# A change to a kernel

A Trainium2 kernel in Tile. Each change is traced through the code before it is run; then its result is given, and at the end why.

## The inputs

From the reference program:

~~~python
D_MODEL = 1024
BATCH = 1
SEQ = 256
DEPTH = 2
F32 = jnp.float32
GRID_W = 64
CTX_LEN = 256
EPS = 1e-6
LRU_WIDTH = D_MODEL // 2
LRU_BLOCKS = 8
LRU_BLOCK = LRU_WIDTH // LRU_BLOCKS
LRU_C = 8.0
CONV_W = 4
CONV_PAD = (2, 1)
GLA_HEADS = 4
GLA_DK = 64
GLA_DV = 128
GLA_KEY = GLA_HEADS * GLA_DK
GLA_VAL = GLA_HEADS * GLA_DV
GLA_RANK = 16
GLA_TAU = 16.0
GLA_CHUNK = 64
MIX_WIDTH = LRU_WIDTH + GLA_VAL
EVEN_SPLITS = (LRU_WIDTH, LRU_WIDTH, GLA_KEY, GLA_KEY, GLA_VAL, GLA_VAL, GLA_RANK, GLA_RANK)
EVEN_IN = sum(EVEN_SPLITS)
ATT_HEADS = 8
KV_HEADS = 2
Q_PER_KV = ATT_HEADS // KV_HEADS
HEAD_DIM = 128
ROPE_THETA = 10000.0
Q_BLOCK = 128
QKV_SPLITS = (ATT_HEADS * HEAD_DIM, KV_HEADS * HEAD_DIM, KV_HEADS * HEAD_DIM)
QKV_WIDTH = sum(QKV_SPLITS)
N_GROUPS = 4
EXPERTS_PER_GROUP = 4
N_EXPERTS = N_GROUPS * EXPERTS_PER_GROUP
EXPERT_HIDDEN = 512
TOP_K = 2
kernel_name = "hybrid_rglru_gla_gqa_hmoe_dit"
~~~

The reference program's inputs, by name, type and shape:

~~~text
x: float32 [1, 256, 1024]
c: float32 [1, 1024]
ctx: float32 [1, 256, 1024]
c_ctx: float32 [1024]
norm1: float32 [2, 1024]
norm2: float32 [2, 1024]
w_ada: float32 [2, 1024, 6144]
b_ada: float32 [2, 6144]
ev_w_in: float32 [1, 1024, 2592]
ev_conv_w: float32 [1, 4, 512]
ev_conv_b: float32 [1, 512]
ev_lru_wa: float32 [1, 2, 8, 64, 64]
ev_lru_ba: float32 [1, 2, 512]
ev_lru_wi: float32 [1, 2, 8, 64, 64]
ev_lru_bi: float32 [1, 2, 512]
ev_lru_lam: float32 [1, 2, 512]
ev_gla_wg: float32 [1, 2, 16, 256]
ev_gla_bg: float32 [1, 2, 256]
ev_gla_norm: float32 [1, 128]
ev_w_out: float32 [1, 1024, 1024]
od_w_qkv: float32 [1, 1024, 1536]
od_q_norm: float32 [1, 128]
od_k_norm: float32 [1, 128]
od_w_o: float32 [1, 1024, 1024]
moe_wg: float32 [2, 1024, 4]
moe_bg: float32 [2, 4]
moe_we: float32 [2, 1024, 16]
moe_be: float32 [2, 16]
moe_w1: float32 [2, 16, 1024, 512]
moe_w3: float32 [2, 16, 1024, 512]
moe_w2: float32 [2, 16, 512, 1024]
~~~

## The kernel

This version passes the check below. Parts that the changes do not touch are left out, as marked.

~~~python
from contextlib import ExitStack
import numpy as np
import concourse.bass as bass
import concourse.tile as tile
from concourse import mybir
from concourse._compat import with_exitstack
from concourse.masks import make_identity
F32 = mybir.dt.float32
F32R = mybir.dt.float32r
BF16 = mybir.dt.bfloat16
I32 = mybir.dt.int32
AF = mybir.ActivationFunctionType
ALU = mybir.AluOpType
AX = mybir.AxisListType
PSUM = bass.MemoryType.PSUM
DRAM = bass.MemoryType.DRAM
P = 128
D = 1024
KD = D // P
NTOK = 512
EPS = 1e-6
NE = 16
FAR = 16384.0
HEADS = 4
CH = 64
GELU_C = 0.7978845608028654
ADA_PER = 3
N_TMP0 = 27
N_TMP1 = 22
N_ACC = 4
N_RAW = 5
N_SPLIT = 4
@with_exitstack
def backbone(ctx, tc, I, out, dbg=None):
    nc = tc.nc
    act, dve, pool, pe, sp = nc.scalar, nc.vector, nc.gpsimd, nc.tensor, nc.sync
    const = ctx.enter_context(tc.tile_pool(name="const", bufs=1))
    rt = ctx.enter_context(tc.tile_pool(name="rt", bufs=1))
    raw_p = ctx.enter_context(tc.tile_pool(name="raw", bufs=N_RAW))
    split_p = ctx.enter_context(tc.tile_pool(name="split", bufs=N_SPLIT))
    acc_p = ctx.enter_context(tc.tile_pool(name="acc", bufs=N_ACC, space=PSUM))
    aux_p = ctx.enter_context(tc.tile_pool(name="aux", bufs=3, space=PSUM))
    ada_p = ctx.enter_context(tc.tile_pool(name="ada", bufs=1, space=PSUM))
    dram = ctx.enter_context(tc.tile_pool(name="dram", bufs=1, space=DRAM))
    def D_(name, ap):
        if dbg is not None:
            dbg(name, ap)
    def acc():
        return acc_p.tile([P, 512], F32, tag="acc", name="acc")
    def aux():
        return aux_p.tile([P, 512], F32, tag="aux", name="aux")
    order, where = [], {}
    slots = [(raw_p, "raw")] * N_RAW
    def plan(key, src):
        where[key] = len(order)
        order.append((key, src))
    def plan_unit(name, w, b):
        for h in range(2):
            plan((name, b, h), w[b, :, h * 2048:(h + 1) * 2048])
    def ada_src(l, j, k):
        return I["w_ada"][l].rearrange("(p k) n -> p k n", k=KD)[:, k, j * 2048:(j + 1) * 2048]
    loaded = {}
    state = {"next": 0, "turn": 0}
    def feed(key):
        i = where[key]
        while state["next"] < min(len(order), i + len(slots)):
            k, src = order[state["next"]]
            pl, tag = slots[state["turn"] % len(slots)]
            r = pl.tile([P, 2048], F32, tag=tag, name="raw")
            sp.dma_start(r, src)
            loaded[k] = r
            state["next"] += 1
            state["turn"] += 1
        return loaded.pop(key)
# ... lines 75 to 90 left out
    def w13(n, l, e, h):
        w = I[("w1", "w3")[n]][l, e].rearrange("(p k) n -> p (k n)", k=KD)
        plan((n, l, e, h), w[:, h * 2048:(h + 1) * 2048])
    def w2_(l, e, h):
        w = I["w2"][l, e].rearrange("(p k) n -> p (k n)", k=4)
        plan((2, l, e, h), w[:, h * 2048:(h + 1) * 2048])
# ... lines 97 to 116 left out
    ident = const.tile([P, P], F32, name="ident")
    make_identity(nc, ident)
    cT = const.tile([P, KD, 32], F32, name="cT")
    pool.memset(cT, 0.0)
    cv = const.tile([P, KD, 2], F32, name="cv")
    sp.dma_start(cv, I["cvec"])
    ce = const.tile([P, KD, 2], F32, name="ce")
    act.activation(ce, cv, AF.Exp, scale=-1.0)
    dve.tensor_scalar(ce, ce, 1.0, None, op0=ALU.add)
    dve.reciprocal(ce, ce)
    dve.tensor_tensor(cT[:, :, 0:2], cv, ce, op=ALU.mult)
    half_neg = const.tile([P, 16], F32, name="half_neg")
    pool.memset(half_neg, -0.5)
    def rsqrt(dst, ssum, n, scale):
        v = const.tile([P, n], F32, tag="rs_v", name="rs_v", bufs=4)
        t = const.tile([P, n], F32, tag="rs_t", name="rs_t", bufs=4)
        dve.tensor_scalar(v, ssum, scale, EPS, op0=ALU.mult, op1=ALU.add)
        pool.tensor_tensor(dst, v, half_neg[:, 0:n], op=ALU.pow)
        dve.tensor_tensor(t, dst, dst, op=ALU.mult)
        dve.scalar_tensor_tensor(t, t, -0.5, v, op0=ALU.mult, op1=ALU.mult)
        dve.scalar_tensor_tensor(dst, t, 1.5, dst, op0=ALU.add, op1=ALU.mult)
    mods = {}
    ada_ps = {}
    def ada_step(l, j, k):
        if k == 0:
            ada_ps["ps"] = ada_p.tile([P, 512], F32, tag="ada", name="ada")
            m = const.tile([P, 512], F32, tag="mod", name=f"mod{l}{j}", bufs=5)
            pool.memset(m, 0.0)
            for i in range(2):
                pool.dma_start(m.rearrange("(c r) n -> c r n", r=32)[:, i, :], I["b_ada"][l, j])
            mods[l, j] = m
        ps, m = ada_ps["ps"], mods[l, j]
        r = feed(("ada", l, j, k))
        for c in range(4):
            pe.matmul(ps[32 * c:32 * c + 32, :], cT[:, k, :], r[:, c * 512:(c + 1) * 512],
                      start=(k == 0), stop=(k == KD - 1))
        if k == KD - 1:
            dve.tensor_tensor(m, ps, m, op=ALU.add)
    ada_todo = [(l, j, k) for l in range(2) for j in range(3) for k in range(KD)]
    def ada_go(n):
        for _ in range(min(n, len(ada_todo))):
            ada_step(*ada_todo.pop(0))
    n1c = const.tile([P, 2, KD], F32, name="n1c")
    def ada_cols(l):
        ps = aux()
        for q in range(4):
            pe.transpose(ps[:, q * P:(q + 1) * P], mods[l, 0][:, q * P:(q + 1) * P], ident)
        v = ps.rearrange("p (q c r) -> p q c r", q=4, c=4)
        A1 = const.tile([P, KD, 2], F32, name=f"A1{l}")
        B1 = const.tile([P, KD, 2], F32, name=f"B1{l}")
        for h in range(2):
            n = n1c[:, l, 4 * h:4 * h + 4].unsqueeze(2).to_broadcast([P, 4, 2])
            dve.scalar_tensor_tensor(A1[:, 4 * h:4 * h + 4, :], v[:, :, 2 + h, 0:2], 1.0, n,
                                     op0=ALU.add, op1=ALU.mult)
            dve.tensor_copy(B1[:, 4 * h:4 * h + 4, :], v[:, :, h, 0:2])
        return A1, B1
    def rows(alloc, i, m, c):
        if i:
            t = alloc("modc")
            for cc in (c, c + 1):
                pool.dma_start(t[32 * cc:32 * cc + 1, :], m[32 * cc + i:32 * cc + i + 1, :])
            m = t
        out_ = []
        for h in range(2):
            b = alloc("row")
            pool.partition_broadcast(b, m[32 * (c + h):32 * (c + h) + 1, :])
            out_.append(b)
        return out_
    def scale2(alloc, l):
        n2 = alloc("n2")[0:64, :]
        pool.dma_start(n2, I["n2rows"][l])
        dve.scalar_tensor_tensor(n2, mods[l, 2][0:64, :], 1.0, n2, op0=ALU.add, op1=ALU.mult)
        return n2
    def split(src, on_act=True):
        hi = split_p.tile([P, 1024], F32R, tag="hi", name="whi")
        lo = split_p.tile([P, 1024], F32R, tag="lo", name="wlo")
        with tc.high_priority():
            if on_act:
                act.activation(hi, src, AF.Copy)
            else:
                dve.tensor_copy(hi, src)
            dve.tensor_tensor(lo, src, hi.bitcast(F32), op=ALU.subtract)
        return hi, lo
    def mm3(ps, a, b, first, last):
        pe.matmul(ps, a[0], b[0], start=first, stop=False)
        pe.matmul(ps, a[0], b[1], start=False, stop=False)
        pe.matmul(ps, a[1], b[0], start=False, stop=last)
    def unit_cols(name, b, hT, done, tokens_still, tiles=range(4), halves=(0, 1), after=None, on_act=True):
        hh, hl = hT
        pss = {m: acc() for m in tiles}
        for n, h in enumerate(halves):
            raw = feed((name, b, h))
            for q in range(2):
                wh, wl = split(raw[:, q * 1024:(q + 1) * 1024], on_act)
                for m in tiles:
                    for kk in range(2):
                        k = 4 * h + 2 * q + kk
                        first, last = n + q + kk == 0, n + q + kk == 3
                        tok = slice(m * P, (m + 1) * P)
                        if tokens_still:
                            w = [x[:, kk * 512:(kk + 1) * 512] for x in (wh, wl)]
                            mm3(pss[m], (hh[:, k, tok], hl[:, k, tok]), w, first, last)
                        else:
                            w = [x[:, kk * 512 + m * P:kk * 512 + (m + 1) * P] for x in (wh, wl)]
                            mm3(pss[m], w, (hh[:, k, :], hl[:, k, :]), first, last)
                    if n + q == 2:
                        done(m, pss[m])
            if after:
                after()
    xres = const.tile([P, 4, D], F32, name="xres")
    def norm_T(l, hp, tmp):
        ss = const.tile([P, 4], F32, name=f"ss1{l}")
        rs = const.tile([P, 4], F32, name=f"rs1{l}")
        hhi = hp.tile([P, KD, NTOK], F32R, tag="hhi", name="hhi")
        hlo = hp.tile([P, KD, NTOK], F32R, tag="hlo", name="hlo")
        for t in range(4):
            jk = split_p.tile([P, D], F32R, tag="hi", name="jk")
            act.activation(jk, xres[:, t, :], AF.Square, accum_out=ss[:, t:t + 1])
            rsqrt(rs[:, t:t + 1], ss[:, t:t + 1], 1, 1.0 / D)
        xn = []
        for t in range(4):
            x = xres[:, t, :] if l == 0 else hp.tile([P, D], F32, tag="x4", name=f"xn{t}", bufs=4)
            dve.tensor_scalar(x, xres[:, t, :], rs[:, t:t + 1], None, op0=ALU.mult)
            xn.append(x)
        if l == 0:
            ada_go(KD)
        A1, B1 = ada_cols(l)
        for k in range(KD):
            ps = aux()
            for t in range(4):
                pe.transpose(ps[:, t * P:(t + 1) * P], xn[t][:, k * P:(k + 1) * P], ident)
            xt = tmp("xt")
            act.activation(xt, ps, AF.Copy)
            for i, sl in ((1, slice(0, 256)), (0, slice(256, 512))):
                dve.tensor_scalar(xt[:, sl], xt[:, sl], A1[:, k, i:i + 1], B1[:, k, i:i + 1],
                                  op0=ALU.mult, op1=ALU.add)
            act.activation(hhi[:, k, :], xt, AF.Copy)
            dve.tensor_tensor(hlo[:, k, :], xt, hhi[:, k, :].bitcast(F32), op=ALU.subtract)
        return hhi, hlo
    rwt = rt.tile([P, 2, KD, 32], F32, name="rwt")
    rbt = rt.tile([P, 2, 20], F32, name="rbt")
    summer = rt.tile([P, 32], F32, name="summer")
    pri = rt.tile([P, 4], F32, name="pri")
    tri = rt.tile([P, 2, P], BF16, name="tri")
    iota = rt.tile([P, P], F32, name="iota")
    tid = rt.tile([P, 4], F32, name="tid")
    def load_router():
        pool.dma_start(rwt, I["rw"])
        pool.dma_start(rbt, I["rb"])
        pool.dma_start(summer, I["summer"])
        pool.dma_start(pri, I["pri"])
        pool.dma_start(iota, I["iota"])
        pool.dma_start(tid, I["tid"])
        pool.memset(tri, 1.0)
        pool.affine_select(tri[:, 0, :], tri[:, 0, :], pattern=[[1, P]], compare_op=ALU.is_gt, fill=0.0,
                           base=0, channel_multiplier=-1)
    h2d = {l: dram.tile([(4, 2)[l] * P, D], F32, name=f"h2d{l}") for l in range(2)}
    yd = {l: dram.tile([2 * (4, 2)[l] * P, D], F32, name=f"yd{l}") for l in range(2)}
    class Route:
        pass
    def route(l, NT, hp, tmp, stream, h2_of):
        R = Route()
        t0, NTK = 4 - NT, NT * P
        def st(name, *shape):
            return rt.tile([P, NT, *shape], F32, tag=name, name=name)
        n2 = scale2(tmp, l)
        A2, B2 = {}, {}
        pl = aux()
        for t in range(NT):
            i = stream(t)
            if i not in A2:
                A2[i] = rows(tmp, i, n2, 0)
                B2[i] = rows(tmp, i, mods[l, 1], 2)
        R.h2 = []
        for t in range(NT):
            i = stream(t)
            x = xres[:, t0 + t, :]
            ss, rs = (rt.tile([P, 1], F32, tag=f"r2{n}{t}", name="r2") for n in range(2))
            jk = split_p.tile([P, D], F32R, tag="hi", name="jk")
            act.activation(jk, x, AF.Square, accum_out=ss)
            rsqrt(rs, ss, 1, 1.0 / D)
            h2 = h2_of(t)
            R.h2.append(h2)
            hv = h2.rearrange("q (k p) -> q p k", k=KD)
            for n in range(2):
                a = tmp("xa2")
                dve.scalar_tensor_tensor(a, x[:, n * 512:(n + 1) * 512], rs, A2[i][n], op0=ALU.mult, op1=ALU.mult)
                dve.tensor_tensor(hv[:, n * 64:(n + 1) * 64, :], a.rearrange("q (p k) -> q p k", k=KD),
                                  B2[i][n].rearrange("q (p k) -> q p k", k=KD), op=ALU.add)
            if l == 0:
                sp.dma_start(h2d[l][t * P:(t + 1) * P, :], h2)
            for hf in range(2):
                ps = aux()
                for kk in range(4):
                    k = 4 * hf + kk
                    pe.transpose(ps[:, kk * P:(kk + 1) * P], h2[:, k * P:(k + 1) * P], ident)
                hT = tmp("h2T")
                act.activation(hT, ps, AF.Copy)
                for kk in range(4):
# ... lines 316 to 326 left out
        def bc(a, n=4):
            return a.to_broadcast([P, NT, n])
        def first_max(x, nm):
            m, eq, km, oh = st(nm + "m", 1), st(nm + "e", 4), st(nm + "k", 1), st(nm + "o", 4)
            dve.tensor_reduce(m, x, axis=AX.X, op=ALU.max)
            dve.tensor_tensor(eq, x, bc(m), op=ALU.is_equal)
            dve.tensor_tensor(eq, eq, pri3, op=ALU.mult)
            dve.tensor_reduce(km, eq, axis=AX.X, op=ALU.max)
            dve.tensor_tensor(oh, pri3, bc(km), op=ALU.is_equal)
            return m, oh
# ... lines 337 to 348 left out
        M = [st(f"M{k}", 4, 4) for k in range(2)]
# ... lines 350 to 353 left out
        M = [m.rearrange("p t g e -> p t (g e)") for m in M]
        Mb = rt.tile([P, NT, NE], BF16, tag="Mb", name="Mb")
# ... lines 356 to 372 left out
        cnt = rt.tile([P, 1], F32, tag="cnt", name="cnt")
        R.cnt = rt.tile([P, 1], I32, tag="cnti", name="cnti")
        dve.tensor_reduce(cnt, pp[:, 64:64 + NE], axis=AX.X, op=ALU.max)
        dve.tensor_copy(R.cnt, cnt)
        def prepare():
# ... lines 378 to 380 left out
            for k in range(2):
                dve.tensor_tensor(tp_, M[k], pos, op=ALU.mult)
                dve.tensor_reduce(R.pk[k], tp_, axis=AX.X, op=ALU.add)
                v = rt.tile([P, NT, 3, NE], F32, tag=f"vals{k}", name=f"vals{k}")
                row = rt.tile([P, NT], F32, tag=f"dst{k}", name=f"dst{k}")
# ... lines 386 to 389 left out
        def tables(base, nm, alloc):
# ... lines 391 to 397 left out
            w = rt.tile([P, NE], F32, tag=nm + "w", name=nm + "w")
            ix = rt.tile([P, 2 * NE], I32, tag=nm + "i", name=nm + "i")
            far = rt.tile([P, 2 * NE], F32, tag=nm + "f", name=nm + "f")
# ... lines 401 to 407 left out
    def gather(l, dst, idx):
        n = h2d[l].shape[0]
        pool.indirect_dma_start(out=dst, out_offset=None, in_=h2d[l],
                                in_offset=bass.IndirectOffsetOnAxis(ap=idx, axis=0),
                                bounds_check=n - 1, oob_is_err=False)
    def scatter(l, idx, src):
        n = yd[l].shape[0]
        pool.indirect_dma_start(out=yd[l], out_offset=bass.IndirectOffsetOnAxis(ap=idx, axis=0),
                                in_=src, in_offset=None, bounds_check=n - 1, oob_is_err=False)
    def spare(l, wk, d4, e, jx, jw):
        ci = wk.tile([P, 2], I32, tag="ci", name="ci")
        cw = wk.tile([P, 1], F32, tag="cw", name="cw")
# ... lines 420 to 432 left out
        he = wk.tile([P, 4, P], F32, tag="he", name="hev")
        for m in range(4):
# ... lines 435 to 442 left out
            sl = wk.tile([P, 512], F32, tag="sl", name="slv")
            act.activation(sl[:, 0:P], ps[:, 0:P], AF.Silu)
            dve.tensor_tensor(he[:, m, :], sl[:, 0:P], ps[:, P:2 * P], op=ALU.mult)
        ps = aux()
        for k in range(4):
            pe.transpose(ps[:, k * P:(k + 1) * P], he[:, k, :], ident)
        hT = wk.tile([P, 512], F32, tag="sl", name="hTv")
        act.activation(hT, ps, AF.Copy)
        y = d4("yv")
        for m in range(4):
            wt = d4("wv")
            src = I["w2"][l, bass.ds(e, 1)].rearrange("o (k p) n -> (o p) k n", p=P)
            sp.dma_start(wt.rearrange("p (k n) -> p k n", k=4), src[:, :, m * 256:(m + 1) * 256])
            ps = aux()
            for k in range(4):
                pe.matmul(ps[:, 0:256], hT[:, k * P:(k + 1) * P], wt[:, k * 256:(k + 1) * 256],
                          start=(k == 0), stop=(k == 3))
            act.activation(y[:, m * 256:(m + 1) * 256], ps[:, 0:256], AF.Copy, scale=cw)
        scatter(l, ci[:, 1:2], y)
    for t in range(4):
        src = I["ctx"] if t < 2 else I["x"]
        sp.dma_start(xres[:, t, :], src[(t % 2) * P:(t % 2 + 1) * P, :])
    pa = ExitStack()
    hp = pa.enter_context(tc.tile_pool(name="hp", bufs=1))
    tp = pa.enter_context(tc.tile_pool(name="tp", bufs=N_TMP0))
    def tmp(name="t"):
        return tp.tile([P, 512], F32, tag="t", name=name)
    pool.dma_start(n1c, I["n1c"])
    pcol = const.tile([P, 4, 12], F32, name="pcol")
    pool.dma_start(pcol, I["pcol"])
    bd = {}
    for d in range(2):
        for g in range(2):
            bd[g, d] = tmp(f"bd{g}{d}")
            pool.dma_start(bd[g, d], I["bd"][g, d])
    hT = norm_T(0, hp, tmp)
    hb = const.tile([P, 4, 4], F32, name="hb")
    dve.tensor_scalar(hb, pcol[:, :, 5:9], 0.5, None, op0=ALU.mult)
    lam = pcol[:, :, 9:11]
    sp4, nsp4, e_, w_, w2s, s_ = (const.tile([P, 4, 2], F32, name=f"lam{n}") for n in range(6))
    act.activation(e_, lam, AF.Abs)
# ... lines 484 to 498 left out
    xa = hp.tile([P, 4, 518], F32, tag="xa", name="xa")
    for o in (0, 1, 258, 259, 260, 517):
        pool.memset(xa[:, :, o:o + 1], 0.0)
    def take_xa(m, ps):
        v = xa[:, m, :].rearrange("p (s n) -> p s n", s=2)
        act.activation(v[:, :, 2:258], ps.rearrange("p (s n) -> p s n", s=2), AF.Copy)
        um = tmp(f"u{m}")
        u3 = um.rearrange("p (s n) -> p s n", s=2)
        dve.tensor_scalar(u3, v[:, :, 0:256], pcol[:, m, 0:1], pcol[:, m, 4:5], op0=ALU.mult, op1=ALU.add)
        for j in range(1, 4):
            dve.scalar_tensor_tensor(u3, v[:, :, j:j + 256], pcol[:, m, j:j + 1], u3,
                                     op0=ALU.mult, op1=ALU.add)
        u[m] = um
    def lru(d):
        A, B, Q = {}, {}, {}
        for m in range(4):
            blk = slice(m * P, (m + 1) * P)
            pr, pi = aux(), aux()
            pe.matmul(pr, bd[0, d][:, blk], u[m], start=True, stop=True)
            pe.matmul(pi, bd[1, d][:, blk], u[m], start=True, stop=True)
            th, a, b, q = tmp("th"), tmp("a"), tmp("b"), tmp("q")
            act.activation(th, pr, AF.Tanh, scale=0.5, bias=hb[:, m, d:d + 1])
            act.activation(b, pi, AF.Tanh, scale=0.5, bias=hb[:, m, 2 + d:3 + d])
            act.activation(a, th, AF.Exp, scale=nsp4[:, m, d:d + 1], bias=nsp4[:, m, d:d + 1])
            act.activation(th, th, AF.Tanh, scale=sp4[:, m, d:d + 1], bias=sp4[:, m, d:d + 1])
            dve.scalar_tensor_tensor(b, b, 1.0, u[m], op0=ALU.add, op1=ALU.mult)
            pool.tensor_tensor(q, a, a, op=ALU.mult)
            dve.scalar_tensor_tensor(q, q, 1.0, th, op0=ALU.add, op1=ALU.mult)
            A[m], B[m], Q[m] = a, b, q
        for m in range(4):
            act.activation(Q[m], Q[m], AF.Sqrt, scale=0.25)
        for m in range(4):
            a, b = A[m], B[m]
            pool.tensor_tensor(b, b, Q[m], op=ALU.mult)
            h = tmp("h")
            if d == 0:
                dve.tensor_tensor_scan(h, a, b, 0.0, op0=ALU.mult, op1=ALU.add)
                hsum[m] = h
            else:
                for s, init in ((0, 0.0), (256, h[:, 0:1])):
                    sl = slice(s, s + 256)
                    dve.tensor_tensor_scan(h[:, sl][:, ::-1], a[:, sl][:, ::-1], b[:, sl][:, ::-1],
                                           init, op0=ALU.mult, op1=ALU.add)
                pool.tensor_tensor(hsum[m], hsum[m], h, op=ALU.add)
    unit_cols("w_in", 0, hT, take_xa, False)
    gbc = const.tile([P, 2, 2], F32, name="gbc")
    pool.dma_start(gbc, I["gbc"])
    gnb = const.tile([P, P], F32, name="gnb")
    pool.dma_start(gnb, I["gnb"])
    msk = const.tile([P, 2, P], I32, name="msk")
    pool.dma_start(msk, I["gmask"])
    wlr = hp.tile([P, KD, 32], F32, name="wlr")
    pool.dma_start(wlr, I["w_lr"])
    lru(0)
    qk = {}
    def take_qk(m, ps):
        qk[m] = tmp(f"qk{m}")
        with tc.high_priority():
            act.activation(qk[m], ps, AF.Copy)
    unit_cols("w_in", 1, hT, take_qk, False, after=lambda: ada_go(ADA_PER))
    lru(1)
    wg4 = tmp("wg4")
    pool.dma_start(wg4, I["wg4"])
    plr = aux()
    for kk in range(2):
        for c in range(4):
            k = 2 * c + kk
            hf = tmp("hf")
            dve.tensor_tensor(hf, hT[0][:, k, :].bitcast(F32), hT[1][:, k, :].bitcast(F32), op=ALU.add)
            pe.matmul(plr[32 * c:32 * c + 32, :], wlr[:, k, :], hf, start=(kk == 0), stop=(kk == 1))
    lrp = tmp("lrp")
    act.activation(lrp, plr, AF.Copy)
    v_ = {}
    def take_v(m, ps):
        v_[m] = tmp(f"v{m}")
        with tc.high_priority():
            act.activation(v_[m], ps, AF.Copy)
    unit_cols("w_in", 2, hT, take_v, True, after=lambda: ada_go(ADA_PER))
    g_, qg, kg, kdT, dec = {}, {}, {}, {}, {}
    for d in range(2):
# ... lines 579 to 581 left out
        for ct in range(2):
            pz = aux()
            pe.matmul(pz, wg4[:, d * 256 + ct * P:d * 256 + (ct + 1) * P], lrp, start=True, stop=True)
            az, mz = tmp("az"), tmp("mz")
            bias = gbc[:, d, ct:ct + 1]
# ... lines 587 to 594 left out
    for d in range(2):
        for ct in range(2):
# ... lines 597 to 604 left out
            dc = const.tile([P, 8], F32, name=f"dec{d}{ct}")
# ... lines 606 to 616 left out
    S = {}
# ... lines 618 to 640 left out
    def take_r(m, ps):
        th = tmp("rth")
        act.activation(th, ps, AF.Tanh, scale=0.5)
        dve.scalar_tensor_tensor(th, th, 1.0, ps, op0=ALU.add, op1=ALU.mult)
        th3 = th.rearrange("p (h e) -> p h e", h=4)
        dve.scalar_tensor_tensor(th3, th3, 0.5, gnb.unsqueeze(1).to_broadcast([P, 4, P]),
                                 op0=ALU.mult, op1=ALU.mult)
        sg[m] = th
    unit_cols("w_in", 3, hT, take_r, True, after=lambda: ada_go(ADA_PER))
    oss = const.tile([P, 16], F32, name="oss")
    ors = const.tile([P, 16], F32, name="ors")
# ... lines 652 to 693 left out
    mhi = hp.tile([P, KD, NTOK], F32R, tag="hhi", name="mhi")
    mlo = hp.tile([P, KD, NTOK], F32R, tag="hlo", name="mlo")
# ... lines 696 to 705 left out
    def take_ga(m, ps):
        x2, x3 = tmp("ga2"), tmp("ga3")
        act.activation(x2, ps, AF.Square)
        dve.tensor_scalar(x2, x2, 0.044715, 1.0, op0=ALU.mult, op1=ALU.add)
        dve.tensor_tensor(x3, x2, ps, op=ALU.mult)
        act.activation(x3, x3, AF.Tanh, scale=GELU_C)
        dve.scalar_tensor_tensor(x3, x3, 1.0, ps, op0=ALU.add, op1=ALU.mult)
        dve.scalar_tensor_tensor(x3, x3, 0.5, hsum[m], op0=ALU.mult, op1=ALU.mult)
        ya[m] = x3
    unit_cols("w_in", 4, hT, take_ga, False, after=lambda: ada_go(ADA_PER))
    for b in range(4):
        ps = aux()
        for t in range(4):
            pe.transpose(ps[:, t * P:(t + 1) * P], yb[t][:, b * P:(b + 1) * P], ident)
        act.activation(mhi[:, 4 + b, :], ps, AF.Copy)
        dve.tensor_tensor(mlo[:, 4 + b, :], ps, mhi[:, 4 + b, :].bitcast(F32), op=ALU.subtract)
# ... lines 722 to 728 left out
    g1 = [rows(tmp, i, mods[0, 1], 0) for i in range(2)]
    for n in range(2):
        def add_res(t, ps, n=n):
            y = tmp("y")
            sl = slice(n * 512, (n + 1) * 512)
            dve.tensor_tensor(y, ps, g1[int(t < 2)][n], op=ALU.mult)
            dve.tensor_tensor(xres[:, t, sl], xres[:, t, sl], y, op=ALU.add)
        unit_cols("w_out", n, (mhi, mlo), add_res, True, halves=(1, 0),
                  after=lambda n=n: ada_go(ADA_PER if n == 0 else 0))
    for t in range(4):
        D_(f"x1{t}", xres[:, t, :])
    h2x = {}
    def h2_of(t):
        if t % 2 == 0:
            h2x[t // 2] = hp.tile([P, 2, D], F32, tag="xa", name="h2x")
        return h2x[t // 2][:, t % 2, :]
    R = route(0, 4, hp, tmp, lambda t: int(t < 2), h2_of)
    R.prepare()
    ix, wgt = R.tables(0, "t0", tmp)
    ada_go(100)
    pa.close()
    pm = ExitStack()
    wk = pm.enter_context(tc.tile_pool(name="wk", bufs=2))
    def d4(name):
        return wk.tile([P, D], F32, tag="d4", name=name, bufs=5)
# ... lines 754 to 760 left out
    def prep_x(e):
# ... lines 762 to 765 left out
        xh = wk.tile([P, KD, P], F32R, tag="xh", name="xh")
        xl = wk.tile([P, KD, P], F32R, tag="xl", name="xl")
# ... lines 768 to 776 left out
    def hidden(e, n, h):
        if h == 0:
            hs[e, n] = acc()
        raw = feed((n, 0, e, h))
        xh, xl = xs[e]
        for q in range(2):
            wh, wl = split(raw[:, q * 1024:(q + 1) * 1024])
            for kk in range(2):
                k = 4 * h + 2 * q + kk
                mm3(hs[e, n], (xh[:, k, :], xl[:, k, :]), [x[:, kk * 512:(kk + 1) * 512] for x in (wh, wl)],
                    k == 0, k == KD - 1)
# ... lines 788 to 790 left out
    for e in range(NE):
        hidden(e, 0, 1)
        sl = wk.tile([P, 512], F32, tag="sl", name="sl")
# ... lines 794 to 796 left out
        he = wk.tile([P, 4, P], F32, tag="he", name="he")
        dve.tensor_tensor(he.rearrange("q k p -> q p k"), sl.rearrange("q (p k) -> q p k", k=4),
                          hs[e, 1].rearrange("q (p k) -> q p k", k=4), op=ALU.mult)
        ps = aux()
        for k in range(4):
            pe.transpose(ps[:, k * P:(k + 1) * P], he[:, k, :], ident)
        hh = wk.tile([P, 512], F32R, tag="hh", name="hh")
        hl = wk.tile([P, 512], F32R, tag="hl", name="hl")
        act.activation(hh, ps, AF.Copy)
        dve.tensor_tensor(hl, ps, hh.bitcast(F32), op=ALU.subtract)
        if e + 1 < NE:
            hidden(e + 1, 0, 0)
        py = [acc(), acc()]
# ... lines 810 to 824 left out
    def rowt(name):
        return wk.tile([P, 512], F32, tag="g2", name=name, bufs=4)
    g2 = [rows(rowt, i, mods[0, 2], 2) for i in range(2)]
    def add_moe(l, d4, t, NT, g2):
        ya, yb = d4("ya"), d4("yb")
        for k, y in ((0, ya), (1, yb)):
            act.dma_start(y, yd[l][(k * NT + t) * P:(k * NT + t + 1) * P, :])
        dve.tensor_tensor(ya, ya, yb, op=ALU.add)
        for n in range(2):
            sl = slice(n * 512, (n + 1) * 512)
            x = xres[:, 4 - NT + t, sl]
            dve.tensor_tensor(ya[:, sl], ya[:, sl], g2[n], op=ALU.mult)
            dve.tensor_tensor(x, x, ya[:, sl], op=ALU.add)
    for t in range(4):
        add_moe(0, d4, t, 4, g2[int(t < 2)])
    pm.close()
    for t in range(4):
        D_(f"x2{t}", xres[:, t, :])
    pb = ExitStack()
    hp1 = pb.enter_context(tc.tile_pool(name="hp1", bufs=1))
    tp1 = pb.enter_context(tc.tile_pool(name="tp1", bufs=N_TMP1))
    def tmp1(name="t"):
        return tp1.tile([P, 512], F32, tag="t", name=name)
    rope = hp1.tile([P, 2, 2, 64], F32, name="rope")
    pool.dma_start(rope, I["rope"])
    qkn = hp1.tile([P, 2, P], F32, name="qkn")
    pool.dma_start(qkn, I["qkn"])
    hT = norm_T(1, hp1, tmp1)
    def heads(raw, w, n, t):
        hs_ = hp1.tile([P, n], F32, tag="hs", name="hs", bufs=4)
        rs = hp1.tile([P, n], F32, tag="hr", name="hr", bufs=4)
        jk = hp1.tile([P, P], F32, tag="jk", name="jk", bufs=2)
# ... lines 857 to 881 left out
    def take_kv(t, ps):
        r = tmp1("kv")
        act.activation(r, ps, AF.Copy)
        vv[t] = r[:, 256:512]
        z = heads(r, 1, 2, t)
        pt = aux()
        for g in range(2):
            pe.transpose(pt[:, g * P:(g + 1) * P], z[:, g * P:(g + 1) * P], ident)
        for g in range(2):
            act.activation(kT[g][:, t * P:(t + 1) * P], pt[:, g * P:(g + 1) * P], AF.Copy)
    unit_cols("w_qkv", 2, hT, take_kv, True)
    qT = {}
    def take_q(b):
        def f(t, ps):
            r = tmp1("q")
            act.activation(r, ps, AF.Copy)
            z = heads(r, 0, 4, t)
            pt = aux()
            for h in range(4):
                pe.transpose(pt[:, h * P:(h + 1) * P], z[:, h * P:(h + 1) * P], ident)
            qT[b, t] = tmp1("qT")
            act.activation(qT[b, t], pt, AF.Copy)
        return f
    for b in range(2):
        unit_cols("w_qkv", b, hT, take_q(b), True, (2, 3))
    ohi = hp1.tile([P, KD, 256], F32R, tag="hhi", name="ohi")
    olo = hp1.tile([P, KD, 256], F32R, tag="hlo", name="olo")
    SC = float(P) ** -0.5
    for h in range(8):
        b, g = h // 4, h // 4
        pT = {}
        for t in (2, 3):
            ps = acc()
            pe.matmul(ps, qT[b, t][:, (h % 4) * P:(h % 4 + 1) * P], kT[g], start=True, stop=True)
            mx = hp1.tile([P, 1], F32, tag="mx", name="mx", bufs=4)
            sm = hp1.tile([P, 1], F32, tag="sm", name="sm", bufs=4)
            dve.tensor_reduce(mx, ps, axis=AX.X, op=ALU.max)
            dve.tensor_scalar(mx, mx, -SC, None, op0=ALU.mult)
            p = tmp1("p")
            act.activation(p, ps, AF.Exp, scale=SC, bias=mx, accum_out=sm)
            dve.reciprocal(sm, sm)
            dve.tensor_scalar(p, p, sm, None, op0=ALU.mult)
            pt = aux()
            for k in range(4):
                pe.transpose(pt[:, k * P:(k + 1) * P], p[:, k * P:(k + 1) * P], ident)
            for k in range(2):
                if t == 2:
                    pT[k] = tmp1("pT")
                dst = pT[k].rearrange("p (k n) -> p k n", k=2)[:, :, (t - 2) * P:(t - 1) * P]
                act.activation(dst, pt[:, k * 256:(k + 1) * 256].rearrange("p (k n) -> p k n", k=2), AF.Copy)
# ... lines 932 to 937 left out
    g1 = rows(tmp1, 0, mods[1, 1], 0)
    for n in range(2):
        def add_res1(t, ps, n=n):
            y = tmp1("y")
            x = xres[:, 2 + t, n * 512:(n + 1) * 512]
            dve.tensor_tensor(y, ps, g1[n], op=ALU.mult)
            dve.tensor_tensor(x, x, y, op=ALU.add)
        unit_cols("w_o", n, (ohi, olo), add_res1, True, (0, 1))
    R = route(1, 2, hp1, tmp1, lambda t: 0, lambda t: xres[:, t, :])
    pb.close()
    pm = ExitStack()
    wk = pm.enter_context(tc.tile_pool(name="wk1", bufs=2))
    HC = P // 2
    def d4b(name):
        return wk.tile([P, D], F32, tag="d4", name=name, bufs=5)
    def rowt1(name):
        return wk.tile([P, 512], F32, tag="g2", name=name, bufs=2)
    g2 = rows(rowt1, 0, mods[1, 2], 2)
    rv = nc.values_load(R.cnt[0:1, 0:1], min_val=0, max_val=2 * P)
    with tc.If(rv > HC):
# ... lines 958 to 964 left out
        for base in range(HC, 2 * P, P):
            jx, jw = R.tables(base, "tv", d4b)
            with tc.For_i(0, NE, 1) as e:
                spare(1, wk, d4b, e, jx, jw)
        for t in range(2):
            add_moe(1, d4b, t, 2, g2)
    mt = rt.tile([P, 2, NE], F32, name="mt")
    pm_ = rt.tile([P, 2, NE], F32, name="pm_")
    wt = rt.tile([P, 2, NE], F32, name="wt")
    tw = rt.tile([P, 2, NE], F32, name="tw")
# ... lines 975 to 977 left out
    OH, CT = [], {}
    for t in range(2):
        oh = wk.tile([P, NE, HC], F32, name=f"OH{t}", bufs=1)
# ... lines 981 to 988 left out
    def gather_pair(p):
        x = wk.tile([P, KD, P], F32, tag="xT", name="xT")
        for hf in range(2):
            ps = ada_p.tile([P, 512], F32, tag="ada", name="gat")
# ... lines 993 to 1003 left out
    OW = []
    for t in range(2):
        ow = wk.tile([P, NE, HC], F32, name=f"OW{t}", bufs=1)
        pool.tensor_tensor(ow, OH[t], wt[:, t, :].unsqueeze(2).to_broadcast([P, NE, HC]), op=ALU.mult)
        OW.append(ow)
    def both(ps, p, lhsT, raws, sl, first, last):
        for o in range(2):
            pe.matmul(ps[o * HC:(o + 1) * HC, :], lhsT[:, o * HC:(o + 1) * HC], raws[o][:, sl], start=first, stop=last)
    for p in range(NE // 2):
# ... lines 1013 to 1021 left out
        sl = wk.tile([P, 512], F32, tag="sl", name="sl")
        act.activation(sl, ps_[0], AF.Silu)
        he = wk.tile([P, 4, P], F32, tag="he", name="he")
        dve.tensor_tensor(he.rearrange("q k p -> q p k"), sl.rearrange("q (p k) -> q p k", k=4),
                          ps_[1].rearrange("q (p k) -> q p k", k=4), op=ALU.mult)
        ps = ada_p.tile([P, 512], F32, tag="ada", name="heT")
        for k in range(4):
            pe.transpose(ps[:, k * P:(k + 1) * P], he[:, k, :], ident)
        hT_ = wk.tile([P, 512], F32, tag="hT", name="hT")
        act.activation(hT_, ps, AF.Copy)
        ps = ada_p.tile([P, 512], F32, tag="ada", name="cT")
        for t in range(2):
            pe.transpose(ps[:, t * P:(t + 1) * P], OW[t][:, 2 * p:2 * p + 2, :].rearrange("p e s -> p (e s)"), ident)
        ct_ = wk.tile([P, 256], F32, tag="ct", name="ct")
        act.activation(ct_, ps[:, 0:256], AF.Copy)
        py = [aux(), aux()]
# ... lines 1038 to 1044 left out
        y = wk.tile([P, D], F32, tag="y", name="y")
# ... lines 1046 to 1051 left out
    for t in range(2):
        for n in range(2):
            sl = slice(n * 512, (n + 1) * 512)
            y = wk.tile([P, 512], F32, tag="sl", name="yo")
            x = xres[:, 2 + t, sl]
            dve.tensor_tensor(y, total[t][n], g2[n], op=ALU.mult)
            dve.tensor_tensor(x, x, y, op=ALU.add)
            sp.dma_start(out[0, t * P:(t + 1) * P, sl], x)
    pm.close()
_OUT_SHAPE = (1, 256, 1024)
def _layout(i):
    f = {}
    f["x"] = i["x"].reshape(256, D)
    f["ctx"] = i["ctx"].reshape(256, D)
    f["cvec"] = np.stack([i["c"].reshape(P, KD), i["c_ctx"].reshape(P, KD)], axis=-1)
    f["w_ada"] = i["w_ada"]
    f["b_ada"] = i["b_ada"].reshape(2, 3, 4, 512)
    f["n1c"] = i["norm1"].reshape(2, KD, P).transpose(2, 0, 1)
    n2 = np.zeros((2, 64, 512), np.float32)
    for c in range(2):
        for s in range(2):
            n2[:, 32 * c + s] = i["norm2"][:, c * 512:(c + 1) * 512]
    f["n2rows"] = n2
    def units(w, cols):
        w = w.reshape(KD, P, -1).transpose(1, 0, 2)
        return np.stack([w[:, :, c:c + 512].reshape(P, KD * 512) for c in cols])
    w = i["ev_w_in"][0]
    f["w_in"] = units(w, (0, 1024, 1536, 2048, 512))
    f["w_lr"] = w.reshape(KD, P, -1).transpose(1, 0, 2)[:, :, 2560:2592]
    f["w_out"] = units(i["ev_w_out"][0], (0, 512))
    f["w_qkv"] = units(i["od_w_qkv"][0], (0, 512, 1024))
    f["w_o"] = units(i["od_w_o"][0], (0, 512))
    fr = np.float32(10000.0) ** (-np.arange(32, dtype=np.float32) / np.float32(32))
    tt = np.arange(256)
    ang = np.concatenate([(tt // 64).astype(np.float32)[:, None] * fr, (tt % 64).astype(np.float32)[:, None] * fr], 1)
    f["rope"] = np.stack([np.cos(ang), np.sin(ang)], 1).astype(np.float32).reshape(2, P, 2, 64).transpose(1, 0, 2, 3)
    qk = np.concatenate([i["od_q_norm"], i["od_k_norm"]])
    f["qkn"] = np.broadcast_to(qk[None], (P, 2, P))
    pc = np.zeros((P, 4, 12), np.float32)
    rows = [*i["ev_conv_w"][0], i["ev_conv_b"][0], *i["ev_lru_ba"][0], *i["ev_lru_bi"][0], *i["ev_lru_lam"][0]]
    for n, r in enumerate(rows):
        pc[:, :, n] = r.reshape(4, P).T
    f["pcol"] = pc
    f["gbc"] = i["ev_gla_bg"][0].reshape(2, 2, P).transpose(2, 0, 1)
    wg = np.zeros((P, 2, 256), np.float32)
    for c in range(4):
        for d in range(2):
# ... lines 1099 to 1101 left out
    bd = np.zeros((2, 2, P, 4, P), np.float32)
# ... lines 1103 to 1108 left out
    same = j // CH == q // CH
    f["gmask"] = np.stack([same & (j <= q), same & (j >= q)], axis=1).astype(np.int32)
    rw = np.zeros((2, P, KD, 32), np.float32)
# ... lines 1112 to 1114 left out
    rb = np.concatenate([i["moe_bg"], i["moe_be"]], axis=1)
    f["rb"] = np.broadcast_to(rb[None], (P, 2, 20))
    f["summer"] = np.tile(np.eye(32, dtype=np.float32), (4, 1))
# ... lines 1118 to 1123 left out
def kernel(**inputs):
    import concourse.bacc as bacc
    from concourse.bass_utils import run_bass_kernel_spmd
    feeds = _layout({k: np.asarray(v) for k, v in inputs.items()})
    nc = bacc.Bacc("TRN2", target_bir_lowering=False, num_devices=1)
    aps = {k: nc.dram_tensor(f"in_{k}_dram", v.shape, mybir.dt.from_np(v.dtype), kind="ExternalInput").ap()
           for k, v in feeds.items()}
    out = nc.dram_tensor("out_0_dram", _OUT_SHAPE, F32, kind="ExternalOutput").ap()
    with tile.TileContext(nc) as tc:
        backbone(tc, aps, out)
    r = run_bass_kernel_spmd(nc, [{f"in_{k}_dram": v for k, v in feeds.items()}], core_ids=[0])
    return r.results[0]["out_0_dram"]
~~~

## The check

Each version is built for the chip and then run in the instruction-level simulator with its race detector on. The run must end, and the outputs must be finite and agree with the reference within bounds. A version can fail by a data race, a semaphore race, a deadlock, NaN or inf, wrong values, a read of memory that it has not written, or a refusal by the build. The simulator fills memory that was never written with NaN and refuses most reads of bytes that still belong to an earlier tile. Tile gives a tile its slot at its first write; tiles of one tag take their slots in the order in which the code first writes them, while other ready work may be reordered; a deadlock over slots is found when the kernel is built.

## Change 1, to the kernel above

~~~diff
--- before.py
+++ after.py
@@ -116,15 +116,21 @@
                 w2_(1, e + o, h)
     ident = const.tile([P, P], F32, name="ident")
     make_identity(nc, ident)
-    cT = const.tile([P, KD, 32], F32, name="cT")
-    pool.memset(cT, 0.0)
     cv = const.tile([P, KD, 2], F32, name="cv")
     sp.dma_start(cv, I["cvec"])
+    n1c = const.tile([P, 2, KD], F32, name="n1c")
+    sp.dma_start(n1c, I["n1c"])
+    mod = const.tile([P, 512], F32, name="mod")
+    sp.dma_start(mod, I["bada"])
+    cT = const.tile([P, 6, KD, 32], F32, name="cT")
+    pool.memset(cT, 0.0)
     ce = const.tile([P, KD, 2], F32, name="ce")
     act.activation(ce, cv, AF.Exp, scale=-1.0)
     dve.tensor_scalar(ce, ce, 1.0, None, op0=ALU.add)
     dve.reciprocal(ce, ce)
-    dve.tensor_tensor(cT[:, :, 0:2], cv, ce, op=ALU.mult)
+    dve.tensor_tensor(ce, cv, ce, op=ALU.mult)
+    for b in range(6):
+        pool.tensor_copy(cT[:, b, :, 2 * b:2 * b + 2], ce)
     half_neg = const.tile([P, 16], F32, name="half_neg")
     pool.memset(half_neg, -0.5)
     def rsqrt(dst, ssum, n, scale):
@@ -135,57 +141,49 @@
         dve.tensor_tensor(t, dst, dst, op=ALU.mult)
         dve.scalar_tensor_tensor(t, t, -0.5, v, op0=ALU.mult, op1=ALU.mult)
         dve.scalar_tensor_tensor(dst, t, 1.5, dst, op0=ALU.add, op1=ALU.mult)
-    mods = {}
     ada_ps = {}
     def ada_step(l, j, k):
         if k == 0:
             ada_ps["ps"] = ada_p.tile([P, 512], F32, tag="ada", name="ada")
-            m = const.tile([P, 512], F32, tag="mod", name=f"mod{l}{j}", bufs=5)
-            pool.memset(m, 0.0)
-            for i in range(2):
-                pool.dma_start(m.rearrange("(c r) n -> c r n", r=32)[:, i, :], I["b_ada"][l, j])
-            mods[l, j] = m
-        ps, m = ada_ps["ps"], mods[l, j]
+        ps, b = ada_ps["ps"], 3 * l + j
         r = feed(("ada", l, j, k))
         for c in range(4):
-            pe.matmul(ps[32 * c:32 * c + 32, :], cT[:, k, :], r[:, c * 512:(c + 1) * 512],
+            pe.matmul(ps[32 * c:32 * c + 32, :], cT[:, b, k, :], r[:, c * 512:(c + 1) * 512],
                       start=(k == 0), stop=(k == KD - 1))
         if k == KD - 1:
-            dve.tensor_tensor(m, ps, m, op=ALU.add)
+            dve.tensor_tensor(mod, ps, mod, op=ALU.add)
     ada_todo = [(l, j, k) for l in range(2) for j in range(3) for k in range(KD)]
     def ada_go(n):
         for _ in range(min(n, len(ada_todo))):
             ada_step(*ada_todo.pop(0))
-    n1c = const.tile([P, 2, KD], F32, name="n1c")
     def ada_cols(l):
         ps = aux()
         for q in range(4):
-            pe.transpose(ps[:, q * P:(q + 1) * P], mods[l, 0][:, q * P:(q + 1) * P], ident)
+            pe.transpose(ps[:, q * P:(q + 1) * P], mod[:, q * P:(q + 1) * P], ident)
         v = ps.rearrange("p (q c r) -> p q c r", q=4, c=4)
+        r0 = 6 * l
         A1 = const.tile([P, KD, 2], F32, name=f"A1{l}")
         B1 = const.tile([P, KD, 2], F32, name=f"B1{l}")
         for h in range(2):
             n = n1c[:, l, 4 * h:4 * h + 4].unsqueeze(2).to_broadcast([P, 4, 2])
-            dve.scalar_tensor_tensor(A1[:, 4 * h:4 * h + 4, :], v[:, :, 2 + h, 0:2], 1.0, n,
+            dve.scalar_tensor_tensor(A1[:, 4 * h:4 * h + 4, :], v[:, :, 2 + h, r0:r0 + 2], 1.0, n,
                                      op0=ALU.add, op1=ALU.mult)
-            dve.tensor_copy(B1[:, 4 * h:4 * h + 4, :], v[:, :, h, 0:2])
+            dve.tensor_copy(B1[:, 4 * h:4 * h + 4, :], v[:, :, h, r0:r0 + 2])
         return A1, B1
-    def rows(alloc, i, m, c):
-        if i:
-            t = alloc("modc")
-            for cc in (c, c + 1):
-                pool.dma_start(t[32 * cc:32 * cc + 1, :], m[32 * cc + i:32 * cc + i + 1, :])
-            m = t
+    def rows(alloc, i, b, m, c):
+        t = alloc("modc")
+        pool.dma_start(t.rearrange("(c r) n -> c r n", r=32)[c:c + 2, 0, :],
+                       m.rearrange("(c r) n -> c r n", r=32)[c:c + 2, 2 * b + i, :])
         out_ = []
         for h in range(2):
-            b = alloc("row")
-            pool.partition_broadcast(b, m[32 * (c + h):32 * (c + h) + 1, :])
-            out_.append(b)
+            r = alloc("row")
+            pool.partition_broadcast(r, t[32 * (c + h):32 * (c + h) + 1, :])
+            out_.append(r)
         return out_
     def scale2(alloc, l):
-        n2 = alloc("n2")[0:64, :]
-        pool.dma_start(n2, I["n2rows"][l])
-        dve.scalar_tensor_tensor(n2, mods[l, 2][0:64, :], 1.0, n2, op0=ALU.add, op1=ALU.mult)
+        n2 = alloc("n2")
+        sp.dma_start(n2, I["n2rows"][l])
+        dve.scalar_tensor_tensor(n2, mod, 1.0, n2, op0=ALU.add, op1=ALU.mult)
         return n2
     def split(src, on_act=True):
         hi = split_p.tile([P, 1024], F32R, tag="hi", name="whi")
@@ -238,15 +236,18 @@
             x = xres[:, t, :] if l == 0 else hp.tile([P, D], F32, tag="x4", name=f"xn{t}", bufs=4)
             dve.tensor_scalar(x, xres[:, t, :], rs[:, t:t + 1], None, op0=ALU.mult)
             xn.append(x)
-        if l == 0:
-            ada_go(KD)
-        A1, B1 = ada_cols(l)
+        xts = []
         for k in range(KD):
             ps = aux()
             for t in range(4):
                 pe.transpose(ps[:, t * P:(t + 1) * P], xn[t][:, k * P:(k + 1) * P], ident)
             xt = tmp("xt")
             act.activation(xt, ps, AF.Copy)
+            xts.append(xt)
+        if l == 0:
+            ada_go(KD)
+        A1, B1 = ada_cols(l)
+        for k, xt in enumerate(xts):
             for i, sl in ((1, slice(0, 256)), (0, slice(256, 512))):
                 dve.tensor_scalar(xt[:, sl], xt[:, sl], A1[:, k, i:i + 1], B1[:, k, i:i + 1],
                                   op0=ALU.mult, op1=ALU.add)
@@ -261,12 +262,12 @@
     iota = rt.tile([P, P], F32, name="iota")
     tid = rt.tile([P, 4], F32, name="tid")
     def load_router():
-        pool.dma_start(rwt, I["rw"])
-        pool.dma_start(rbt, I["rb"])
-        pool.dma_start(summer, I["summer"])
-        pool.dma_start(pri, I["pri"])
-        pool.dma_start(iota, I["iota"])
-        pool.dma_start(tid, I["tid"])
+        sp.dma_start(rwt, I["rw"])
+        sp.dma_start(rbt, I["rb"])
+        sp.dma_start(summer, I["summer"])
+        sp.dma_start(pri, I["pri"])
+        sp.dma_start(iota, I["iota"])
+        sp.dma_start(tid, I["tid"])
         pool.memset(tri, 1.0)
         pool.affine_select(tri[:, 0, :], tri[:, 0, :], pattern=[[1, P]], compare_op=ALU.is_gt, fill=0.0,
                            base=0, channel_multiplier=-1)
@@ -285,8 +286,8 @@
         for t in range(NT):
             i = stream(t)
             if i not in A2:
-                A2[i] = rows(tmp, i, n2, 0)
-                B2[i] = rows(tmp, i, mods[l, 1], 2)
+                A2[i] = rows(tmp, i, 3 * l + 2, n2, 0)
+                B2[i] = rows(tmp, i, 3 * l + 1, mod, 2)
         R.h2 = []
         for t in range(NT):
             i = stream(t)
@@ -467,15 +468,14 @@
     tp = pa.enter_context(tc.tile_pool(name="tp", bufs=N_TMP0))
     def tmp(name="t"):
         return tp.tile([P, 512], F32, tag="t", name=name)
-    pool.dma_start(n1c, I["n1c"])
+    hT = norm_T(0, hp, tmp)
     pcol = const.tile([P, 4, 12], F32, name="pcol")
-    pool.dma_start(pcol, I["pcol"])
+    sp.dma_start(pcol, I["pcol"])
     bd = {}
     for d in range(2):
         for g in range(2):
             bd[g, d] = tmp(f"bd{g}{d}")
-            pool.dma_start(bd[g, d], I["bd"][g, d])
-    hT = norm_T(0, hp, tmp)
+            sp.dma_start(bd[g, d], I["bd"][g, d])
     hb = const.tile([P, 4, 4], F32, name="hb")
     dve.tensor_scalar(hb, pcol[:, :, 5:9], 0.5, None, op0=ALU.mult)
     lam = pcol[:, :, 9:11]
@@ -542,13 +542,13 @@
                 pool.tensor_tensor(hsum[m], hsum[m], h, op=ALU.add)
     unit_cols("w_in", 0, hT, take_xa, False)
     gbc = const.tile([P, 2, 2], F32, name="gbc")
-    pool.dma_start(gbc, I["gbc"])
+    sp.dma_start(gbc, I["gbc"])
     gnb = const.tile([P, P], F32, name="gnb")
-    pool.dma_start(gnb, I["gnb"])
+    sp.dma_start(gnb, I["gnb"])
     msk = const.tile([P, 2, P], I32, name="msk")
-    pool.dma_start(msk, I["gmask"])
+    sp.dma_start(msk, I["gmask"])
     wlr = hp.tile([P, KD, 32], F32, name="wlr")
-    pool.dma_start(wlr, I["w_lr"])
+    sp.dma_start(wlr, I["w_lr"])
     lru(0)
     qk = {}
     def take_qk(m, ps):
@@ -558,7 +558,7 @@
     unit_cols("w_in", 1, hT, take_qk, False, after=lambda: ada_go(ADA_PER))
     lru(1)
     wg4 = tmp("wg4")
-    pool.dma_start(wg4, I["wg4"])
+    sp.dma_start(wg4, I["wg4"])
     plr = aux()
     for kk in range(2):
         for c in range(4):
@@ -726,7 +726,7 @@
     for t in range(4):
         src = I["ctx"] if t < 2 else I["x"]
         pool.dma_start(xres[:, t, :], src[(t % 2) * P:(t % 2 + 1) * P, :])
-    g1 = [rows(tmp, i, mods[0, 1], 0) for i in range(2)]
+    g1 = [rows(tmp, i, 1, mod, 0) for i in range(2)]
     for n in range(2):
         def add_res(t, ps, n=n):
             y = tmp("y")
@@ -824,7 +824,7 @@
         scatter(0, ix[:, NE + e:NE + e + 1], y)
     def rowt(name):
         return wk.tile([P, 512], F32, tag="g2", name=name, bufs=4)
-    g2 = [rows(rowt, i, mods[0, 2], 2) for i in range(2)]
+    g2 = [rows(rowt, i, 2, mod, 2) for i in range(2)]
     def add_moe(l, d4, t, NT, g2):
         ya, yb = d4("ya"), d4("yb")
         for k, y in ((0, ya), (1, yb)):
@@ -935,7 +935,7 @@
                       start=(k == 0), stop=(k == 3))
         act.activation(ohi[:, h, :], po[:, 0:256], AF.Copy)
         dve.tensor_tensor(olo[:, h, :], po[:, 0:256], ohi[:, h, :].bitcast(F32), op=ALU.subtract)
-    g1 = rows(tmp1, 0, mods[1, 1], 0)
+    g1 = rows(tmp1, 0, 4, mod, 0)
     for n in range(2):
         def add_res1(t, ps, n=n):
             y = tmp1("y")
@@ -952,7 +952,7 @@
         return wk.tile([P, D], F32, tag="d4", name=name, bufs=5)
     def rowt1(name):
         return wk.tile([P, 512], F32, tag="g2", name=name, bufs=2)
-    g2 = rows(rowt1, 0, mods[1, 2], 2)
+    g2 = rows(rowt1, 0, 5, mod, 2)
     rv = nc.values_load(R.cnt[0:1, 0:1], min_val=0, max_val=2 * P)
     with tc.If(rv > HC):
         z = d4b("z")
@@ -1065,13 +1065,18 @@
     f["ctx"] = i["ctx"].reshape(256, D)
     f["cvec"] = np.stack([i["c"].reshape(P, KD), i["c_ctx"].reshape(P, KD)], axis=-1)
     f["w_ada"] = i["w_ada"]
-    f["b_ada"] = i["b_ada"].reshape(2, 3, 4, 512)
     f["n1c"] = i["norm1"].reshape(2, KD, P).transpose(2, 0, 1)
-    n2 = np.zeros((2, 64, 512), np.float32)
-    for c in range(2):
+    n2 = np.zeros((2, P, 512), np.float32)
+    ba = np.zeros((P, 512), np.float32)
+    for c in range(4):
         for s in range(2):
-            n2[:, 32 * c + s] = i["norm2"][:, c * 512:(c + 1) * 512]
+            for l in range(2):
+                if c < 2:
+                    n2[l, 32 * c + 2 * (3 * l + 2) + s] = i["norm2"][l, c * 512:(c + 1) * 512]
+                for j in range(3):
+                    ba[32 * c + 2 * (3 * l + j) + s] = i["b_ada"].reshape(2, 3, 4, 512)[l, j, c]
     f["n2rows"] = n2
+    f["bada"] = ba
     def units(w, cols):
         w = w.reshape(KD, P, -1).transpose(1, 0, 2)
         return np.stack([w[:, :, c:c + 512].reshape(P, KD * 512) for c in cols])
~~~

### Trace

1. The diff, hunk by hunk.
 - Prologue: `cT` becomes `[P, 6, KD, 32]`; new `mod` `[P, 512]` is loaded from `I["bada"]`; `n1c` moves up; six `pool.tensor_copy` writes go into `cT`.
 - `ada_step`: six `mod` tiles (tag `mod`, bufs=5) become one; PSUM tag `ada` is kept.
 - `ada_cols`: reads columns `r0:r0+2`, with `r0 = 6*l`.
 - `rows`: now allocates `modc` on every call, with one strided DMA.
 - `scale2`: covers all 128 partitions.
 - `norm_T`: eight `xt` tiles are live before `ada_go(KD)` and `ada_cols`.
 - `load_router`, `pcol`, `bd`, `gbc`, `gnb`, `msk`, `wlr`, `wg4`: queue changes from pool to sp; `pcol` and `bd` come after `norm_T`.
 - Callers of `rows`: two in route, `g1` twice, `g2` with `rowt` (tag `g2`, bufs=4), `g2` with `rowt1` (tag `g2`, bufs=2).
 - `_layout`: new `bada`, and `n2rows` becomes `(2, P, 512)`.

2. Does one `mod` hold six blocks correctly? `cT` is zeroed, then `cT[:, b, :, 2*b:2*b+2]` receives `ce`. For b=0 the columns are 0:2, for b=3 they are 6:8, for b=5 they are 10:12, all under 32. The matmul for block b writes 32 rows per quadrant, of which only rows 2b and 2b+1 are nonzero. `dve.tensor_tensor(mod, ps, mod, op=ALU.add)` therefore adds zero to the other blocks' rows. `bada` row `32*c + 2*(3*l+j) + s` carries the bias of exactly that row. The values agree with the old ones.

3. Is any block read before its steps have run? The old dictionary would have raised an error for a missing block, and now nothing would. The counts are 8 steps in `norm_T`; then `after` runs twice per unit with 3 steps each, giving 14, 20, 26, 32 after units 1 to 4. `g1` needs block 1, which is 16 steps, and 32 are done. After w_out with n=0 there are 38, and route 0 needs block 2 at 24. `ada_go(100)` finishes all 48. Every reader comes later in program order, and Tile tracks the tile's dependencies, so later adds into `mod` wait for earlier readers.

4. PSUM group flags in `ada_step`: each quadrant c has its own accumulation group with `start=(k == 0)`. The Trainium skill says that a first matmul's zero region is the bank times the quadrants written, so the four groups do not clear each other. This is unchanged and sound.

5. `ada_cols`: the view is `v[:, q, c, r]`; for l=0 it reads r 0:2 (block 0) and for l=1 it reads 6:8 (block 3). `scale2` forms `(mod + 1) * n2rows`; `n2rows` is nonzero on rows `32c + 2*(3l+2) + s` for c below 2, and `rows` is asked for `b = 3*l + 2`, c=0. The indices match.

6. Unwritten bytes in `modc`? The DMA fills rows 32c and 32(c+1), and `partition_broadcast` reads rows `32*(c+h)` for h in 0 and 1. These are the same two rows. The tile's other rows hold nothing and nobody reads them.

7. Engines and space. `pool.tensor_copy` stays in SBUF. The sp DMAs are plain float32 or int32 with no cast. `cT` grows from 1024 to 6144 bytes per partition, while five mod slots of 2048 become one, so the total shrinks by 3072.

8. `norm_T` slots: eight `xt` plus nothing else big in 27 (layer 0) or 22 (layer 1) slots, with each aux bank evacuated at once by the Copy. `bd` is first written afterwards and its first reader is `lru(0)`. No shortage arises.

9. Layer 0 callers on `tmp`: each call needs three slots, one of which is returned after its second broadcast. Route 0 takes 1 + 4×3 = 13 tiles, 9 of them lasting. The pool has 27, and the extra `modc` at each site is transient. The live total depends partly on omitted lines, but nothing printed nears the limit.

10. `g2` with `rowt`, bufs=4. The first writes are modc0, r0, r1, modc1, r2, r3. modc0 frees after r1's broadcast, so r2 can take its slot. r3 then faces r0, r1, modc1, r2, and modc1 is read by the very broadcast that writes r3. Is that a cycle? r0 and r1 are read only in `add_moe` for t=2 and 3, via `g2[int(t < 2)]`. Those vector instructions do not need r3, and ready work may be reordered. The `d4` tag has 5 slots: with ya0 and ya1 held, three remain, and ya2, yb2, ya3, yb3 pass because yb2 is freed after its add. So r0 and r1 can be released without r3, and so can r2, which is read only by the n=0 multiplies for t=0 and 1; r3 gets a slot. The old code reached the same four occupants (r0, r1, modc, r2), so its passing agrees with this count.

11. `g2 = rows(rowt1, 0, 5, mod, 2)`, with `return wk.tile([P, 512], F32, tag="g2", name=name, bufs=2)`. The old call had i=0, so it skipped `modc` and wrote two tiles into two slots. Now the first writes are:
 - `modc` by the DMA: slot 0;
 - r0 by `partition_broadcast(r, t[64:65, :])`: slot 1;
 - r1 by `partition_broadcast(r, t[96:97, :])`: needs a third slot.
 `modc` cannot be released before this second broadcast has read it, and that instruction is the one waiting for the slot.

12. Can r0 be released first, as in step 10? Its readers are `dve.tensor_tensor(ya[:, sl], ya[:, sl], g2[n], op=ALU.mult)` for n=0 inside `add_moe(1, d4b, t, 2, g2)`, and `dve.tensor_tensor(y, total[t][n], g2[n], op=ALU.mult)` at the end. The former sits in `with tc.If(rv > HC):`, whose body is scheduled as one unit and cannot interleave with outside instructions. The same body reads `g2[1]`, which is r1. So r0's release needs the block, the block needs r1, and r1 needs a slot held by r0 or by `modc`. No reordering opens this: it is a closed cycle with only two slots.

13. Could a slot come from elsewhere? The tag `g2` in the pool `wk1` is used only through `rowt1` in the printed lines, and its bufs=2 is untouched by the diff. Omitted code could only add users of the tag, not slots.

14. Weighing. Values, indices, unwritten bytes and the layer 0 slots close. The layer 1 `g2` request needs three simultaneously live tiles in two slots, independent of timing and data. The slot scheduler should find this while building, before any value is computed. The forecast is a deadlock over the `g2` slots.

Verdict before the run: it deadlocks (chance of passing: 3 in 100).

### Result

The version deadlocked.

~~~text
DeadlockException: Deadlock detected!
Tile raw_7965 (needed by I-7966, InstDMACopy from kernel.py::70) is waiting for a slot of tag 'raw' (without tag= or offset=, a tile's tag is its name) of pool 'raw' (bufs=5); all of that tag's slots are held by raw_7119, raw_7153, raw_7195, raw_7229, raw_7963.
Tile row_7445 (needed by I-7446, InstPartitionBroadcast from kernel.py::180) is waiting for a slot of tag 'g2' of pool 'wk1' (bufs=2); all of that tag's slots are held by modc_7441, row_7443.
If the tiles on a line above must be live at the same time, raise bufs= for their tag or give some of them another tag.
  line 1137, in kernel: with tile.TileContext(nc) as tc:
~~~

## Trying a fix

Step 11 found it, and step 12 closed the cycle: `row_7445` is r1, while `modc_7441` and `row_7443` fill both `g2` slots of `wk1`. The five held `raw` slots are likely downstream, their readers waiting behind the `If`. The repair must supply a third slot.

~~~diff
--- before.py
+++ after.py
@@ -952,5 +952,5 @@
         return wk.tile([P, D], F32, tag="d4", name=name, bufs=5)
     def rowt1(name):
-        return wk.tile([P, 512], F32, tag="g2", name=name, bufs=2)
+        return wk.tile([P, 512], F32, tag="g2", name=name, bufs=3)
     g2 = rows(rowt1, 0, 5, mod, 2)
     rv = nc.values_load(R.cnt[0:1, 0:1], min_val=0, max_val=2 * P)
~~~

With three slots, `modc`, r0 and r1 are live together, so the second broadcast needs no release and the `If` can be scheduled. The slot costs 2048 bytes per partition, and the change freed 3072 in `const`, so the total stays 1024 below the passing version. The layer 0 `g2` tag is absent from the message. What remains is a fault that the build never reached, such as a value or a race in the new strided copy in `rows`. Chance of passing: 90 in 100.

The patched version passed the check.

The build completes and the check passes, though the patched version was not run on a chip. The patch cures the fault for the check, with every part of the change kept; it gives up 2048 of the 3072 bytes per partition that the change freed. The pass also shows that layer 0's four `g2` slots suffice. Why the `raw` slots were held was a guess, which the pass fits but does not prove.

## Why change 1 failed

The deciding rule is that a tile holds its slot from its first write until its last use: the check above states when the slot is given, and the message shows holders blocking a later first write. Before the change, `if i:` protected the layer 1 call, since i = 0 made no `modc` and two rows met two slots.

On a chip. The build stops while the instructions are being ordered, so no program exists and nothing reaches a chip.

The trace in hindsight. The forecast was right. Step 11 decided it, and step 12 closed the way out by showing that the `tc.If` body needs both rows. Step 10's account of four slots in `wk` is borne out: the patched version left `bufs=4` there and was built.

Step 9 says "13 tiles, 9 of them lasting". The 13 is right (1 + 4×3), but in the printed lines eight rows last: `n2` has no printed reader after the two A2 copies. That step also rested on left-out lines, as it said. The second waiting tag, `raw`, was not foreseen.

To carry over. When a helper that used to skip a scratch tile now allocates it on every call, recount at each caller the tiles of that tag live at each first write in the helper against that caller's `bufs`, and check whether any holder can be released without the waiting tile.
